# A change to a kernel

A Trainium2 kernel in raw Bass. Each change is traced through the code before it is run; then its result is given, and at the end why.

## The inputs

From the reference program:

~~~python
D_MODEL = 1024
BATCH = 1
SEQ = 128
DEPTH = 1
DEC_BATCH = 1
DEC_SEQ = 512
PAST_LEN = 128
GRID_W = 64
RMS_EPS = 1e-6
S5_WIDTH = D_MODEL // 2
S5_GROUP = 16
S5_GROUPS = S5_WIDTH // S5_GROUP
S5_STATE = 64
HG_HEADS = 4
HG_DK = 128
HG_DV = (D_MODEL // 2) // HG_HEADS
HG_WIDTH = HG_HEADS * HG_DV
HG_KW = HG_HEADS * HG_DK
HG_CHUNK = 64
N_EXPERTS = 16
N_GROUPS = 4
EXPERTS_PER_GROUP = N_EXPERTS // N_GROUPS
TOP_K = 2
D_FF = D_MODEL
MOE_BLOCK = 128
IN_COLS = S5_WIDTH + 3 * HG_KW + 2 * HG_WIDTH + 2 * D_MODEL
IN_SPLITS = (S5_WIDTH, S5_WIDTH + HG_KW, S5_WIDTH + 2 * HG_KW, S5_WIDTH + 3 * HG_KW,
             S5_WIDTH + 3 * HG_KW + HG_WIDTH, S5_WIDTH + 3 * HG_KW + 2 * HG_WIDTH,
             S5_WIDTH + 3 * HG_KW + 2 * HG_WIDTH + D_MODEL)
kernel_name = 'hybrid_s5_hgrn2_moe_diffusion_step'
~~~

The reference program's inputs, by name, type and shape:

~~~text
x_prompt: float32 [1, 128, 1024]
x_sample: float32 [1, 512, 1024]
state_s5_re: float32 [1, 1, 2, 32, 64]
state_s5_im: float32 [1, 1, 2, 32, 64]
state_hg: float32 [1, 1, 2, 4, 128, 128]
c: float32 [1, 1024]
c_ctx: float32 [1024]
w_ada: float32 [1, 1024, 6144]
b_ada: float32 [1, 6144]
norm1_w: float32 [1, 1024]
norm2_w: float32 [1, 1024]
w_in: float32 [1, 1024, 5120]
s5_lam_re: float32 [1, 2, 32, 64]
s5_lam_im: float32 [1, 2, 32, 64]
s5_log_step: float32 [1, 2, 32]
s5_b_re: float32 [1, 32, 64, 16]
s5_b_im: float32 [1, 32, 64, 16]
s5_c_re: float32 [1, 32, 16, 64]
s5_c_im: float32 [1, 32, 16, 64]
s5_d: float32 [1, 32, 16]
s5_w_glu: float32 [1, 512, 512]
s5_b_glu: float32 [1, 512]
hg_lb_logits: float32 [1, 2, 512]
hg_norm_w: float32 [1, 512]
w_br_s5: float32 [1, 512, 1024]
w_br_hg: float32 [1, 512, 1024]
w_out: float32 [1, 1024, 1024]
router_w: float32 [1024, 16]
router_b: float32 [16]
moe_w_gate: float32 [1, 16, 1024, 1024]
moe_w_up: float32 [1, 16, 1024, 1024]
moe_w_down: float32 [1, 16, 1024, 1024]
norm_f_w: float32 [1024]
~~~

## The kernel

This version passes the check below. Parts that the changes do not touch are left out, as marked.

~~~python
import numpy as np
import concourse.bass as bass
from concourse import mybir
from contextlib import ExitStack
F32 = mybir.dt.float32
I32 = mybir.dt.int32
U8 = mybir.dt.uint8
ALU = mybir.AluOpType
ACT = mybir.ActivationFunctionType
AX = mybir.AxisListType
P = 128
D = 1024
KD = D // P
SAMPLE = 512
PROMPT = 128
TOK = SAMPLE + PROMPT
HALF = TOK // 2
CH = TOK // P
SCH = SAMPLE // P
EPS = 1e-6
BLK = 8
NB = TOK // BLK
SB = SAMPLE // BLK
PB = PROMPT // BLK
GROUPS, STATE, GC = 32, 64, 16
PAIRS = GROUPS // 2
# ... lines 27 to 30 left out
HEADS = 4
# ... lines 32 to 34 left out
MB = 64
OVER = (2 * TOK - EXPERTS) // MB
NBLK = EXPERTS + OVER
X_ROWS = (NBLK + 2) * MB
# ... lines 39 to 48 stand in the diff
SMALL = {}
_at = 0
for _name, _n in (("lam_re", 32), ("lam_im", 32), ("log_step", 32), ("b_re", 256), ("b_im", 256), ("c_re", 256),
                  ("c_im", 256), ("h0", 64), ("cvec", 16), ("b_ada", 48), ("norm1", 8), ("norm2", 8),
                  ("lb_logits", 8), ("hg_norm", 4), ("b_glu", 4), ("s5_d", 8), ("router_b", 16),
                  ("pos_row", 32), ("pos_col", 256), ("id16", 16), ("count", 48)):
# ... lines 55 to 60 left out
def hybrid_step(nc, x_t, x_rows, pos_rows, small, const, masks, stream, w_out, norm_f, hg_state, router_w,
                w_gate, w_up, w_down, y_rows, s5_new, hg_new):
    ctx = ExitStack()
    with ctx:
# ... lines 65 to 68 left out
        def at(name, offset, shape, dt=F32):
            return nc.alloc_sbuf_tensor_at(name, shape, dt, offset=base + offset)
        top = [0]
        def put(name, shape, dt=F32):
            size = 4 if dt != U8 else 1
            for n in shape[1:]:
                size *= n
            here = top[0]
            top[0] = (here + size + 63) // 64 * 64
            return at(name, here, shape, dt)
# ... lines 79 to 96 left out
        sc2 = put("scan_tmp2", [P, 2, SLOT])
        dmat = put("skip_diag", [P, 8, GC])
        small_end = top[0]
        h_t = put("h_t", [P, KD, TOK])
        ring0 = top[0]
        ring = put("weight_ring", [P, RING, KD, P])
        qs0 = top[0]
        q = put("q", [P, HEADS, TOK])
        ff0 = top[0]
        ff = put("f_fwd", [P, HEADS, TOK])
# ... lines 107 to 114 stand in the diff
        uf = put("u_blocks", [P, GROUPS, NB])
        tmp0 = top[0]
        tmp = put("tmp", [P, 2560])
        w0 = top[0]
        wt = put("toeplitz", [P, 4, 8, P])
        end = top[0]
        assert base + end <= nc.sbuf_usable_end, (base + end, nc.sbuf_usable_end)
        x_tt = at("x_t_sb", ff0, [P, KD, TOK])
# ... lines 123 to 131 stand in the diff
        sig_glu = at("glu_gate", tmp0, [P, 2, HALF])
        ys0 = end - 4 * TOK * 4
        y_s5 = at("y_s5", ys0, [P, 4, TOK])
        kf = at("k_fwd", pool0, [P, HEADS, TOK])
        kb = at("k_bwd", pool0 + 10240, [P, HEADS, TOK])
        ex = at("exp_tmp", pool0 + 20480, [P, HEADS, TOK])
        node_x = [at("node_x0", pool0 + 30720, [P, HEADS, TOK]), at("node_x1", pool0 + 40960, [P, HEADS, TOK])]
        att = at("att", pool0 + 51200, [P, CH, HEADS, P])
        kd_t = at("kd_t", pool0 + 51200, [P, CH, HEADS, P])
        st = at("hg_states", pool0 + 61440, [P, 2, CH, HEADS, P])
# ... lines 142 to 151 left out
        a2_row = at("scale2_row", pool0, [P, 2, D])
        b2_row = at("shift2_row", pool0 + 8192, [P, 2, D])
        wo = at("w_out_sb", pool0 + 30720, [P, KD, D])
        xp = at("x_and_pos", pool0 + 63488, [P, 2, 2, D])
        x2 = at("x2", small_end, [P, CH, D])
        g2_row = at("gate2_row", ring0, [P, 2, D])
        nf_row = at("norm_f_row", ring0 + 8192, [P, D])
        g1_row = at("gate1_row", gone, [P, 2, D])
        diag2 = at("row_diag2", ring0 + 12288, [P, 2, 512])
# ... lines 161 to 172 stand in the diff
        rint = at("router_ints", gone + 24 * 320 + 2560, [P, 80], I32)
        rms2 = at("row_rms", gone + 24 * 320 + 2560 + 320, [P, 8 * CH])
        rw = at("router_w_sb", gone + 24 * 320 + 2560 + 512, [P, KD, EXPERTS])
        assert gone + 24 * 320 + 2560 + 512 + 512 <= small_end
        w_slot = [at(f"expert_w{s}", end - (s + 1) * 4096, [P, KD, P]) for s in range(3 * KF)]
# ... lines 178 to 189 left out
        def pair_flat(job):
            n = job % 3
            return ps[:, 2 * n:2 * n + 2, :]
# ... lines 193 to 200 left out
        const_in = sem("const_in")
        masks_in = sem("masks_in")
        tile_in = [sem(f"tile_in{s}") for s in range(RING)]
# ... lines 204 to 221 left out
        mask_ready = sem("mask_ready")
        act_took = sem("act_took")
# ... lines 224 to 226 left out
        for_act = sem("for_act")
# ... lines 228 to 234 left out
        hg0_in = sem("hg0_in")
# ... lines 236 to 255 left out
        f_pos = sem("f_pos")
        f_log = sem("f_log")
# ... lines 258 to 260 left out
        e_sub = sem("e_sub")
        e_exp = sem("e_exp")
        for_dve = sem("for_dve")
# ... lines 264 to 275 left out
        gpre_ready = sem("gpre_ready")
        h_ready = sem("h_ready")
# ... lines 278 to 287 left out
        ada_selected = sem("ada_selected")
        xs_ready = sem("xs_ready")
        g_ready = sem("g_ready")
# ... lines 291 to 298 stand in the diff
        V = {}
        for name, count in (("ada1", 1), ("k", 4), ("ada2", 1), ("kv", 8), ("diag", 5), ("node", 14 * CH + 4), ("o", 5),
                            ("br", 44), ("wo", 10), ("prefix", 1), ("row", 4)):
            V[name] = n
            n += count
# ... lines 304 to 309 left out
        def bc(ap, axis, m):
            shape = list(ap.shape)
            return ap.unsqueeze(axis).broadcast_to(tuple(shape[:axis] + [m] + shape[axis:]))
        ident, ones = con("ident"), con("ones")
        TOTAL, DEST = NBLK, NBLK + 1
        START = DEST + 2 * CH
        EXPERT = START + EXPERTS
        IN_MERGE = 12
# ... lines 318 to 323 stand in the diff
        def squares_job(c):
            return A["head"] + HEAD_JOBS.index(f"S{c}")
        def br_job(q, a):
            return V["br"] + 2 * q + min(q, IN_MERGE) + a
        def row_job(n):
            return br_job(n, 2) if n < IN_MERGE else V["row"] + n - IN_MERGE
        STEPS = [(d, l) for d in range(2) for l in range(LEVELS)]
        RAW1 = (A["ada1a"], A["ada1a"] + 1, A["ada1a"] + 2, A["ada1b"])
        def raw3_job(i):
            return A["fill"] + 2 * i
# ... lines 334 to 343 left out
        def _(sp):
            sp.dma_start(sm[:, :], small).then_inc(small_in, 16)
            sp.dma_start(x_tt[:, :, :], x_t).then_inc(x_in, 16)
            for s in range(RING):
                sp.dma_start(ring[:, s, :, :], stream[s, :, :, :]).then_inc(tile_in[s], 16)
                if s == 1:
                    sp.dma_start(cst[:, :], const).then_inc(const_in, 16)
            sp.dma_start(mask_f[:, :, :], masks).then_inc(masks_in, 16)
            with sp.Fori(1, TILES // RING) as i:
                for s in range(RING):
                    sp.wait_ge(tile_used, i * RING + (s - RING + 1))
                    sp.dma_start(ring[:, s, :, :], stream[bass.ds(i * RING + s, 1), :, :, :]
                                 .rearrange("a p k c -> p (a k) c")).then_inc(tile_in[s], 16)
            for t in range(TILES // RING * RING, TILES):
                sp.wait_ge(tile_used, t - RING + 1)
                sp.dma_start(ring[:, t % RING, :, :], stream[t, :, :, :]).then_inc(tile_in[t % RING], 16)
# ... lines 360 to 373 left out
            for f in range(KF):
                if f == 5:
                    sp.wait_ge(act_took, h2_job("L", CH - 1) + 1)
# ... lines 377 to 402 left out
        def toeplitz(eng, which, loaded):
            for s in which:
                lo = (BLK - 1 - s) * GC
                for r in range(4):
                    eng.dma_start(wt[s * GC:(s + 1) * GC, r, :, :],
                                  kc[r * 32:r * 32 + GC, :, lo:lo + P]).then_inc(loaded, 16)
        ZEROED = 16 * ((X_ROWS + P - 1) // P + (OVER * MB + P - 1) // P - 2)
        @block.gpsimd
        def _(pool):
# ... lines 412 to 417 left out
            nc.gpsimd.tensor_copy(mask[:, :, :], mask_f[:, :, :]).then_inc(mask_ready, 1)
            pool.wait_ge(mask_ready, 1)
            pool.wait_ge(act_took, A["u"] + 4)
            pool.dma_start(u_dram.rearrange("m p s b -> p m (s b)"),
                           u_perm[:, :, :, :].rearrange("p m s b -> p m (s b)")).then_inc(u_stored, 16)
            pool.wait_ge(u_stored, 16)
            u_src = u_dram.rearrange("m p s b -> (m p) s b").rearrange("(g c) s b -> s c g b", c=GC)
            for s in range(BLK):
                pool.dma_start(uf[s * GC:(s + 1) * GC, :, :], u_src[s, :, :, :]).then_inc(u_loaded, 16)
# ... lines 427 to 440 left out
            pool.dma_start(s5_new, xh[:, NB, :]).then_inc(s5_out, 16)
            pool.wait_ge(act_took, A["y"] + 4)
            g_dst = g_dram.rearrange("g c t b -> t c g b")
            for t8 in range(BLK):
                pool.dma_start(g_dst[t8, :, :, :], yg[t8 * GC:(t8 + 1) * GC, :, :]).then_inc(g_stored, 16)
            pool.wait_ge(g_stored, 16 * BLK)
# ... lines 447 to 467 left out
            with pool.Fori(0, NBLK) as i:
                with pool.If(i < blocks):
# ... lines 470 to 472 left out
                    for half in range(2):
                        pool.dma_start(y_sorted[bass.ds(i * MB, MB), 512 * half:512 * half + 512],
                                       y_blk[MB * half:MB * half + MB, :]).then_inc(y_stored, 16)
# ... lines 476 to 485 left out
        def _(act):
# ... lines 487 to 491 left out
            nc.scalar.activation(lt[:, 2, :], par("log_step"), ACT.Exp).then_inc(step_ready, 1)
            act.wait_ge(lb_sub, 1)
            nc.scalar.activation(lb[:, :], lb[:, :], ACT.Exp).then_inc(lb_exp, 1)
            def take(job, out, func, src=None, **kw):
                act.wait_ge(for_act, job + 1)
                nc.scalar.activation(out, pair(job) if src is None else src, func, **kw).then_inc(act_took, 1)
            def take_rows(job, out, count):
                take(job, out[:, 0:count * P], ACT.Copy, pair_flat(job)[:, 0, 0:count * P])
# ... lines 500 to 508 left out
            act.wait_ge(const_in, 16)
            take(A["ss1"], rms[:, :, :], ACT.Sqrt, scale=1.0 / D, bias=eps)
            take_rows(RAW1[3], ada_rows1[3], GRP)
            for k in range(KD):
                act.wait_ge(xs_ready, k + 1)
                for cv, (lo, hi) in enumerate(((0, SAMPLE), (SAMPLE, TOK))):
                    last = nc.scalar.activation(h_t[:, k, lo:hi], x_tt[:, k, lo:hi], ACT.Identity,
                                                bias=mod[:, k, cv:cv + 1])
                last.then_inc(h_ready, 1)
            def halves(ap):
                return ap.rearrange("p (a t) -> p a t", a=2)
            for m in range(4):
                act.wait_ge(for_act, A["u"] + m + 1)
                for a in range(2):
# ... lines 523 to 534 stand in the diff
                job = A["x"] + n
                c0 = d * 32 + ri * PAIRS + 8 * half
                src = pair(job).rearrange("p a (i b) -> p a i b", b=NB)
                act.wait_ge(for_act, job + 1)
                one = src[:, :, :, 0:SB - 1] if d == 0 else src[:, :, :, SB - 1:0:-1]
                two = src[:, :, :, SB:NB] if d == 0 else src[:, :, :, NB - 1:SB - 1:-1]
                nc.scalar.activation(xh[:, 1:SB, c0:c0 + 8].rearrange("p s (a i) -> p a i s", a=2), one, ACT.Copy)
                nc.scalar.activation(xh[:, SB + 1:NB + 1, c0:c0 + 8].rearrange("p s (a i) -> p a i s", a=2), two,
# ... lines 543 to 582 stand in the diff
                if n == CH:
                    act.wait_ge(for_dve, V["kv"] + 4)
                job = A["kt"] + n
                take(job, kd_t[:, c, :, :].rearrange("p h d -> p (h d)"), ACT.Copy, pair_flat(job)[:, 0, :])
            for n in range(len(STEPS)):
                exp_in_place(3 + n)
                if n % 3 == 1 and n < 12:
                    i = n // 3
                    act.wait_ge(for_dve, (V["ada2"] if i == 0 else end_job(i - 1)) + 1)
                    take_rows(raw3_job(i), ada_rows, end_tiles(i))
                elif n % 3 == 0 and n > 0:
                    take(g_job(n // 3 - 1), halves(g_hg[:, n // 3 - 1, :]), ACT.Copy)
            for d in range(2):
                act.wait_ge(e_sub, 17 + d)
                nc.scalar.activation(ex[:, :, :], (ff if d == 0 else fb)[:, :, :], ACT.Exp).then_inc(e_exp, 1)
            act.wait_ge(act_took, g_job(3) + 1)
            nc.scalar.activation(g_hg[:, :, :], g_hg[:, :, :], ACT.Silu).then_inc(g_ready, 1)
            def square_o(c):
                act.wait_ge(for_dve, V["o"] + c + 1)
                nc.scalar.activation(o_sq[:, c % 2, :, :], bank(V["o"] + c).rearrange("p (h t) -> p h t", h=HEADS),
                                     ACT.Square).then_inc(osq_ready, 1)
            def rstd_o(*chunks):
                for c in chunks:
                    if c >= 2:
                        act.wait_ge(dve_took, V["o"] + c - 1)
# ... lines 608 to 610 left out
                for c in chunks:
                    act.wait_ge(act_took, squares_job(c) + 1)
# ... lines 613 to 616 left out
            act.wait_ge(e_exp, 18)
# ... lines 618 to 639 left out
            def take_h2(c):
                job = h2_job("T", c)
                act.wait_ge(for_act, job + 1)
                nc.scalar.activation(h2_t[c][:, :, :].rearrange("p (a k) t -> p a k t", a=2),
                                     pair_flat(job).rearrange("p a (k t) -> p a k t", t=P), ACT.Copy)\
                    .then_inc(act_took, 1)
# ... lines 646 to 663 left out
            act.wait_ge(act_took, h2_job("L", CH - 1) + 1)
            nc.scalar.activation(rt[:, 0, :], rt[:, 0, :], ACT.Sigmoid).then_inc(logit_in, 1)
# ... lines 666 to 676 left out
            with act.Fori(0, NBLK) as i:
                with act.If(i < blocks):
                    for f in range(KF):
                        act.wait_ge(gu_done, i * KF + f + 1)
                        nc.scalar.activation(silu[:, f % 2, :], ps[:, f % 2, 0:MB], ACT.Silu).then_inc(silu_ready, 1)
# ... lines 682 to 694 left out
        def _(dve):
            steps = [0]
            vec = nc.vector
            def note(ins):
                steps[0] += 1
                ins.then_inc(dve_step, 1)
            def settle():
                dve.wait_ge(dve_step, steps[0])
# ... lines 703 to 788 left out
            def input_matrices(d):
# ... lines 790 to 801 left out
                vec.tensor_tensor(g_im, g_im, t, ALU.add).then_inc(gpre_ready, 1)
            def vectors(job, j0, count):
                dve.wait_ge(for_dve, job + 1)
                bias = bc(par("b_ada")[:, j0:j0 + count], 2, 2)
                src = bank(job)[:, 0:2 * count].rearrange("p (j v) -> p j v", v=2)
                took(vec.tensor_tensor(mod[:, j0:j0 + count, :], src, bias, ALU.add), job)
            dve.wait_ge(act_took, A["ss1"] + 1)
# ... lines 809 to 818 left out
            dve.wait_ge(for_act, A["ss1"] + 1)
            b_re = par("b_re").rearrange("p (g c) -> p g c", c=GC)
            b_im = par("b_im").rearrange("p (g c) -> p g c", c=GC)
            t256 = tmp[:, 0:PAIRS * GC].rearrange("p (g c) -> p g c", c=GC)
            for d in range(2):
                f_re = bc(fr[:, d * PAIRS:(d + 1) * PAIRS], 2, GC)
                f_im = bc(fi[:, d * PAIRS:(d + 1) * PAIRS], 2, GC)
                o_re = bbar[:, 0, d, 0:PAIRS * GC].rearrange("p (g c) -> p g c", c=GC)
                o_im = bbar[:, 1, d, 0:PAIRS * GC].rearrange("p (g c) -> p g c", c=GC)
                note(vec.tensor_tensor(o_re, f_re, b_re, ALU.mult))
                done(vec.tensor_tensor(t256, f_im, b_im, ALU.mult))
                done(vec.tensor_tensor(o_re, o_re, t256, ALU.subtract))
# ... lines 831 to 843 stand in the diff
                    dve.wait_ge(for_dve, job + 1)
                    src = bank(job).rearrange("p (j d c) -> p j d c", j=2, d=2)
                    cols = kc[:, 4 * (n // 2) + n % 2:4 * (n // 2) + n % 2 + 3:2, :]
                    note(vec.tensor_copy(cols[:, :, 0:P], src[:, :, 1, :]))
                    note(vec.tensor_copy(cols[:, :, P:KW], src[:, :, 0, GC:P]))
                    settle()
                    mid = cols[:, :, P - GC:P]
                    took(vec.tensor_tensor(mid, mid, src[:, :, 0, 0:GC], ALU.add), job)
                vec.tensor_tensor(kc[:, :, P - GC:P], kc[:, :, P - GC:P], dmat[:, :, :], ALU.add).then_inc(kc_ready, 1)
            def output_matrices(d):
                table = pw if d == 0 else pwr
                c_re = bc(par("c_re").rearrange("p (g c) -> p g c", c=GC), 2, BLK + 1)
                c_im = bc(par("c_im").rearrange("p (g c) -> p g c", c=GC), 2, BLK + 1)
                p_re = bc(table[:, :, 0, d * PAIRS:(d + 1) * PAIRS].rearrange("p n g -> p g n"), 3, GC)
                p_im = bc(table[:, :, 1, d * PAIRS:(d + 1) * PAIRS].rearrange("p n g -> p g n"), 3, GC)
                t = tmp[:, 0:PAIRS * (BLK + 1) * GC].rearrange("p (g n c) -> p g n c", g=PAIRS, c=GC)
                m_re, m_im = m_lhs[:, d, 0, :, :, :], m_lhs[:, d, 1, :, :, :]
                note(vec.tensor_tensor(m_re, c_re, p_re, ALU.mult))
                done(vec.tensor_tensor(t, c_im, p_im, ALU.mult))
                done(vec.tensor_tensor(m_re, m_re, t, ALU.subtract))
                note(vec.tensor_tensor(m_im, c_re, p_im, ALU.mult))
# ... lines 865 to 874 stand in the diff
            for i in range(SB - 1):
                if i == K_STEP:
                    take_kernels()
# ... lines 878 to 886 left out
                                           aimp[:, :].rearrange("p (d r g) -> p d r g", d=2, r=2), ALU.mult))
                dve.wait_ge(dve_step, steps[0] - m)
                note(vec.tensor_tensor(t1, t1, h_out, ALU.add))
# ... lines 890 to 910 stand in the diff
                    run = f_all[:, h, :] if d == 0 else f_all[:, h, ::-1]
# ... lines 912 to 918 stand in the diff
                src = g_t[:, m, :].rearrange("p (t b) -> p t b", t=BLK)
                gate = sig_glu[:, :, :].rearrange("p a n -> p (a n)").rearrange("p (t b) -> p t b", t=BLK)
                vec.tensor_tensor(out, src, gate, ALU.mult).then_inc(glu_used, 1)
# ... lines 922 to 925 left out
            for d in range(2):
                f_all, k_all = (ff, kf) if d == 0 else (fb, kb)
                b = f_all[:, :, :].rearrange("p h (c t) -> p (h c) t", t=P)
                far = b[:, :, P - 1:P] if d == 0 else b[:, :, 0:1]
                vec.tensor_tensor(ex[:, :, :].rearrange("p h (c t) -> p (h c) t", t=P),
                                  far.broadcast_to((P, HEADS * CH, P)), b, ALU.subtract).then_inc(e_sub, 1)
# ... lines 932 to 937 stand in the diff
                d, c = divmod(n, 4)
                c = (0, 1, 2, SCH)[c] if d == 0 else (3, 2, 1, SCH)[c]
                job = V["kv"] + n
                dve.wait_ge(for_dve, job + 1)
# ... lines 942 to 951 left out
            dve.wait_ge(for_act, A["kt"] + 10)
            vec.tensor_tensor(node_x[1][:, :, :], kf[:, :, :], kb[:, :, :], ALU.add).then_inc(diag_ready, 1)
            def take_diag():
                for c in range(CH):
                    job = V["diag"] + c
                    dve.wait_ge(for_dve, job + 1)
                    took(vec.tensor_tensor(att[:, c, :, :], bank(job).rearrange("p (h t) -> p h t", h=HEADS),
                                           bc(ident, 1, HEADS), ALU.mult), job)
            def take_nodes(s):
                d, l = STEPS[s]
                dve.wait_ge(mask_ready, 1)
                half = (P // 2) >> l
# ... lines 964 to 966 left out
                for c in range(CH):
                    job = node_job(s, c)
                    dve.wait_ge(for_dve, job + 1)
# ... lines 970 to 976 left out
            for s, (d, l) in enumerate(STEPS):
                half = (P // 2) >> l
                f_all, k_all = (ff, kf) if d == 0 else (fb, kb)
# ... lines 980 to 990 left out
                two.then_inc(e_sub, 1)
# ... lines 992 to 995 left out
                dve.wait_ge(e_exp, 3 + s)
# ... lines 997 to 1002 left out
            vec.nop().then_inc(e_sub, 1)
            take_nodes(len(STEPS) - 1)
            take_vectors(len(STEPS) - 1)
            dve.wait_ge(dve_took, V["o"])
# ... lines 1007 to 1009 left out
            for d in range(2):
                dve.wait_ge(e_exp, 17 + d)
                vec.tensor_tensor(node_x[d][:, :, :], q[:, :, :], ex[:, :, :], ALU.mult).then_inc(qd_ready, 1)
                dve.wait_ge(qd_ready, d + 1)
                if d == 0:
                    vec.nop().then_inc(e_sub, 1)
            dve.wait_ge(g_ready, 1)
            for c in range(CH):
                job = V["o"] + c
                dve.wait_ge(rstd_ready, c + 1)
                dve.wait_ge(for_dve, job + 1)
# ... lines 1021 to 1035 left out
            def take_row(n):
                job = row_job(n)
                dve.wait_ge(for_dve, job + 1)
                took(vec.tensor_copy(ROWS[n // 4][0][:, n // 2 % 2, 512 * (n % 2):512 * (n % 2) + 512], bank(job)), job)
            make_diag(0)
            for m in range(KD):
                for w in range(2):
                    dve.wait_ge(act_took, gate_job(2 * m + w) + 1)
                    for a in range(2):
                        job = br_job(2 * m + w, a)
                        dve.wait_ge(for_dve, job + 1)
# ... lines 1047 to 1056 left out
            for c in range(CH):
# ... lines 1058 to 1061 left out
                for half in range(2):
                    job = V["wo"] + 2 * c + half
                    cols = slice(512 * half, 512 * half + 512)
                    dve.wait_ge(for_dve, job + 1)
# ... lines 1066 to 1103 left out
            dve.wait_ge(for_dve, job + 1)
# ... lines 1105 to 1120 left out
            done(vec.tensor_tensor(over, bc(ov, 2, more), bc(par("count")[:, 1:1 + more], 1, EXPERTS), ALU.is_gt))
# ... lines 1122 to 1194 left out
        def _(pe):
            mm = nc.tensor.matmul
            def act_bank(job):
                if job >= 3:
                    pe.wait_ge(act_took, job - 2)
            def dve_bank(job):
                if job >= 2:
                    pe.wait_ge(dve_took, job - 1)
            owed = [0]
            def free_tiles(n=1):
                owed[0] += n
            def first(ins):
                if owed[0]:
                    ins.then_inc(tile_used, owed[0])
                    owed[0] = 0
            def tile(t):
                pe.wait_ge(tile_in[t % RING], 16 * (t // RING + 1))
                return ring[:, t % RING, :, :]
            def project(job, t, used=1, by_row=False):
                act_bank(job)
                w = tile(t)
                for k in range(KD):
                    if by_row:
                        pe.wait_ge(h_ready, k + 1)
                    for a in range(2):
                        last = mm(pair(job)[:, a, :], w[:, k, :], h_t[:, k, a * HALF:(a + 1) * HALF],
                                  start=(k == 0), stop=(k == KD - 1))
                        if k == 0 and a == 0:
                            first(last)
                last.then_inc(for_act, 1)
                free_tiles(used)
            def half_project(job, t, a, used=1):
# ... lines 1227 to 1233 left out
                if a == 1:
                    last.then_inc(for_act, 1)
                    free_tiles(used)
            def ada(job, t0, count):
                act_bank(job)
                for j in range(count):
                    w = tile(t0 + j)
                    for k in range(KD):
                        rows = slice(32 * (k % 4), 32 * (k % 4) + 32)
                        last = mm(pair_flat(job)[rows, 0, j * P:(j + 1) * P], csil[:, k, :], w[:, k, :],
                                  start=(k < 4), stop=(k >= 4))
                        if k == 0:
                            first(last)
                    free_tiles()
                last.then_inc(for_act, 1)
            def select(job, raw, rows, j0, count):
                pe.wait_ge(act_took, raw + 1)
                for j in range(count):
                    last = mm(bank(job)[:, 2 * (j0 + j):2 * (j0 + j) + 2], rows[:, j * P:(j + 1) * P],
                              con("select"), start=True, stop=True)
                return last
            def head_squares(c):
# ... lines 1256 to 1258 left out
                nc.tensor.matmul(pair_flat(job)[:, 0, :], ones, o_sq[:, c % 2, :, :].rearrange("p h t -> p (h t)"),
                                 start=True, stop=True).then_inc(for_act, 1)
            def outputs(c):
# ... lines 1262 to 1270 left out
                last.then_inc(for_dve, 1)
            def gate(n, halves=(0, 1)):
# ... lines 1273 to 1279 left out
            pe.wait_ge(const_in, 16)
            pe.wait_ge(sq_ready, 1)
            for k in range(KD):
                for a in range(2):
                    last = mm(pair(A["ss1"])[:, a, :], ones, x_sq[:, k, a * HALF:(a + 1) * HALF], start=(k == 0),
                              stop=(k == KD - 1))
                    if k == 0 and a == 0:
                        first(last)
            last.then_inc(for_act, 1)
            ada(RAW1[3], T_ADA1 + GRP * 3, GRP)
            dve_bank(V["ada1"])
            for i in range(4):
                last = select(V["ada1"], RAW1[i], ada_rows1[i], GRP * i, GRP)
            last.then_inc(for_dve, 1)
# ... lines 1294 to 1300 stand in the diff
                pe.wait_ge(gpre_ready, d + 1)
                act_bank(job)
                for i in range(8):
                    last = nc.tensor.transpose(pair_flat(job)[:, i // 4, (i % 4) * P:(i % 4) * P + P],
                                               gpre[d][:, ri, 8 * half + i, :, :].rearrange("p s c -> p (s c)"), ident)
                last.then_inc(for_act, 1)
            pe.wait_ge(u_loaded, 16 * BLK)
            pe.wait_ge(act_took, A["gt"] + 8)
            for n in range(8):
                d, ri, half = n // 4, n // 2 % 2, n % 2
                job = A["x"] + n
                act_bank(job)
                for i in range(8):
# ... lines 1314 to 1324 stand in the diff
                dve_bank(job)
                g2 = n % 2
                for jj in range(2):
                    j = 4 * (n // 2) + 2 * jj + g2
                    rows = slice(g2 * STATE, (g2 + 1) * STATE)
                    for d in range(2):
                        for r in range(4):
                            pr = 4 * (j // 2) + r
                            for ri in range(2):
                                last = mm(bank(job)[32 * r:32 * r + 32, (2 * jj + d) * P:(2 * jj + d + 1) * P],
                                          bbar[rows, ri, d, pr * GC:pr * GC + 32],
                                          m_lhs[rows, d, ri, pr, d:d + BLK, :].rearrange("p t c -> p (t c)"),
                                          start=(ri == 0), stop=(ri == 1))
                                if ri == 0:
# ... lines 1339 to 1359 stand in the diff
                job = A["y"] + n
                act_bank(job)
                for i in range(4):
                    for g2 in range(2):
                        last = mm(pair(job)[:, g2, i * NB:(i + 1) * NB], wt[:, i, 2 * n + g2, :],
                                  uf[:, 2 * (4 * n + i) + g2, :], start=(i == 0), stop=False, skip_group_check=True)
                        if i == 0 and g2 == 0:
                            first(last)
                for i in range(4):
                    pr = 4 * n + i
                    for ri in range(2):
                        for d in range(2):
                            col = d * 32 + ri * PAIRS + pr
                            for lo, hi in ((0, NB),) if d == 0 else ((0, SB), (SB, NB)):
                                for g2 in range(2):
                                    rows = slice(g2 * STATE, (g2 + 1) * STATE)
                                    lhs = m_lhs[rows, d, ri, pr, 1 - d:1 - d + BLK, :].rearrange("p t c -> p (t c)")
                                    if d == 0:
                                        rhs = xh[rows, 0:NB, col]
                                    elif lo == 0:
                                        rhs = xh[rows, SB - 1::-1, col]
                                    else:
                                        rhs = xh[rows, NB - 1:SB - 1:-1, col]
# ... lines 1383 to 1396 stand in the diff
                act_bank(job)
                w = tile(T_GLU + m // 2)
                for k in range(4):
                    for a in range(2):
                        last = mm(pair(job)[:, a, :], w[:, 4 * (m % 2) + k, :], g_t[:, k, a * HALF:(a + 1) * HALF],
                                  start=(k == 0), stop=(k == 3))
                        if k == 0 and a == 0:
# ... lines 1404 to 1409 stand in the diff
                    job = A["kt"] + d * CH + c
                    act_bank(job)
                    for h in range(HEADS):
                        last = nc.tensor.transpose(pair_flat(job)[:, 0, h * P:(h + 1) * P],
                                                   node_x[d][:, h, c * P:(c + 1) * P], ident)
                        if h == 0:
                            first(last)
                    last.then_inc(for_act, 1)
                pe.wait_ge(act_took, A["kt"] + (d + 1) * CH)
                for n, c in enumerate((0, 1, 2, SCH) if d == 0 else (3, 2, 1, SCH)):
# ... lines 1420 to 1424 left out
                    last.then_inc(for_dve, 1)
            pe.wait_ge(diag_ready, 1)
            for c in range(CH):
# ... lines 1428 to 1432 left out
                last.then_inc(for_dve, 1)
            for s in range(len(STEPS)):
                pe.wait_ge(node_ready, s + 1)
                x = node_x[s % 2]
                for c in range(CH):
# ... lines 1438 to 1444 left out
                    last.then_inc(for_dve, 1)
                i = s // 3
                if i < 4:
# ... lines 1448 to 1452 left out
                    if s % 3 == 1:
                        dve_bank(end_job(i))
                        select(end_job(i), raw3_job(i), ada_rows, 0, end_tiles(i)).then_inc(for_dve, 1)
# ... lines 1456 to 1475 left out
            def spread(n):
# ... lines 1477 to 1479 left out
                mm(bank(job), ones, (diag if n < IN_MERGE else diag2)[:, n % 2, :], start=True, stop=True).then_inc(for_dve, 1)
            pe.wait_ge(y_s5_ready, 1)
            for m in range(KD):
                for w in range(2):
# ... lines 1484 to 1489 left out
                    for a in range(2):
# ... lines 1491 to 1497 left out
                        last.then_inc(for_dve, 1)
# ... lines 1499 to 1501 left out
            pe.wait_ge(for_dve, br_job(15, 1) + 1)
            pe.nop().then_inc(tile_used, owed[0])
            def turn_h2(c):
# ... lines 1505 to 1510 left out
                last.then_inc(for_act, 1)
            def logits(c):
                job = h2_job("L", c)
                act_bank(job)
                pe.wait_ge(act_took, h2_job("T", c) + 1)
# ... lines 1516 to 1518 left out
                last.then_inc(for_act, 1)
# ... lines 1520 to 1522 left out
            for c in range(CH):
                for half in range(2):
# ... lines 1525 to 1529 left out
                    last.then_inc(for_dve, 1)
# ... lines 1531 to 1546 left out
            mm(bank(job)[:, 80:160], ones, rt[:, 5, :], start=True, stop=True).then_inc(for_dve, 1)
# ... lines 1548 to 1604 left out
def _constants():
# ... lines 1606 to 1618 left out
    for l in range(LEVELS):
        half = (P // 2) >> l
# ... lines 1621 to 1630 left out
        return np.concatenate([np.sin(ang), np.cos(ang)], axis=-1).astype(np.float32)
# ... lines 1632 to 1634 left out
def kernel(**inputs):
# ... lines 1636 to 1646 left out
    def fill(name, x):
        at, n = SMALL[name]
# ... lines 1649 to 1670 left out
    fill("router_b", a["router_b"][None, :])
    fill("pos_row", row.T.reshape(4, P, 8).transpose(1, 0, 2).reshape(P, 32))
    fill("pos_col", col.T.reshape(4, P, 64).transpose(1, 0, 2).reshape(P, 256))
    fill("id16", np.tile(np.concatenate([np.eye(GC), np.zeros((GC, GC))]), (4, 1)))
    fill("count", np.arange(48)[None, :])
    ada = _tiles(a["w_ada"][0], 48)
    w_in = _tiles(a["w_in"][0], 40)
    glu = _tiles(a["s5_w_glu"][0], 4)
    glu = glu.reshape(2, 2, P, 4, P).transpose(0, 2, 1, 3, 4).reshape(2, P, KD, P)
# ... lines 1680 to 1686 stand in the diff
        "x_t": x_all.T.reshape(KD, P, TOK).transpose(1, 0, 2),
        "x_rows": x_all.reshape(CH, P, D),
        "pos_rows": full.reshape(SCH, P, D),
        "small": small,
        "const": cst,
        "masks": masks,
        "stream": stream,
# ... lines 1694 to 1717 left out
~~~

## The check

Each version is built for the chip and then run in the instruction-level simulator with its race detector on. The run must end, and the outputs must be finite and agree with the reference within bounds. A version can fail by a data race, a semaphore race, a deadlock, NaN or inf, wrong values, a read of memory that it has not written, or a refusal by the build. The simulator fills memory that was never written with NaN and refuses most reads of bytes that still belong to an earlier tile.

## Change 1, to the kernel above

~~~diff
--- before.py
+++ after.py
@@ -39,10 +39,11 @@
 Y_ROWS = NBLK * MB
 DFF = 1024
 KF = DFF // P
-T_ADA1, T_U, T_Q, T_FF, T_FB, T_V, T_ADA2, T_GLU, T_FILL, T_MERGE = 0, 16, 20, 24, 28, 32, 36, 54, 56, 74
+T_ADA1, T_U, T_V, T_FF, T_FB, T_GLU, T_ADA2, T_FILL, T_MERGE = 0, 16, 20, 24, 28, 34, 38, 56, 74
+T_Q = (32, 33, 36, 37)
 TILES = T_MERGE + 3 * KD
 RING = 6
-ADA_MID = T_GLU - T_ADA2
+ADA_MID = T_FILL - T_ADA2
 ADA_END = 48 - 16 - ADA_MID
 GRP = 4
 K_STEP = 10
@@ -107,8 +108,7 @@
         fb = put("f_bwd", [P, HEADS, TOK])
         v = put("v", [P, CH, 512])
         pool0 = top[0]
-        gt = put("g_lhs", [P, 2, 2, PAIRS, P])
-        put("output_matrices_rest", [P, 1024])
+        m_lhs = put("m_lhs", [P, 2, 2, PAIRS, BLK + 1, GC])
         xh0 = top[0]
         xh = put("block_states", [P, NB + 1, SLOT])
         uf0 = top[0]
@@ -123,9 +123,9 @@
         x_sq = at("x_squared", uf0, [P, KD, TOK])
         mask_f = at("masks_f32", ff0 + 20480, [P, 2 * LEVELS, P])
         rms = at("rms", qs0, [P, 2, HALF])
-        u_perm = at("u_permuted", w0, [P, 4, BLK, NB])
-        gpre = [at("g_pre0", xh0, [P, 2, PAIRS, BLK, GC]), at("g_pre1", ff0, [P, 2, PAIRS, BLK, GC])]
-        m_lhs = at("m_lhs", pool0, [P, 2, 2, PAIRS, BLK + 1, GC])
+        u_perm = at("u_permuted", uf0, [P, 4, BLK, NB])
+        gpre = [at("g_pre0", w0, [P, 2, PAIRS, BLK, GC]), at("g_pre1", ff0, [P, 2, PAIRS, BLK, GC])]
+        gt = [at("g_lhs0", w0, [P, 2, PAIRS, P]), at("g_lhs1", ff0, [P, 2, PAIRS, P])]
         kc = at("kernels", tmp0, [P, 8, KW])
         yg = at("s5_out", tmp0, [P, GROUPS, NB])
         g_t = at("gelu_t", uf0, [P, 4, TOK])
@@ -161,12 +161,12 @@
         h2 = at("h2", qs0 + 20480, [P, CH, D])
         h2_t = [at(f"h2_t{c}", ring0 + 12288 + 4096 * c if c < 3 else pool0 + 16384 + 4096 * (c - 3), [P, KD, P])
                 for c in range(CH)]
-        zero = at("zero", w0, [P, 512])
+        zero = at("zero", end, [P, 512])
         w_diag = at("weight_diag", ring0 + 16384, [P, 2 * CH, P])
         ada_rows = at("ada_rows", end, [P, GRP * P])
         assert base + end + 2048 <= nc.sbuf_usable_end
         ada_rows1 = [at(f"ada_rows1_{i}", pool0 + 2048 * i, [P, GRP * P]) for i in range(4)]
-        ada_rows2 = [at(f"ada_rows2_{i}", w0 + 2048 * i, [P, GRP * P]) for i in range(3)]
+        ada_rows2 = [at(f"ada_rows2_{i}", pool0 + 51200 + 2048 * i, [P, GRP * P]) for i in range(3)]
         ada_rows2 += [ada_rows, ada_rows2[0]]
         rt = at("router_tiles", gone, [P, 24, CH * EXPERTS])
         rcmp = at("router_compare", gone + 24 * 320, [P, 2, CH * EXPERTS * EPG])
@@ -291,8 +291,8 @@
         prod_ready = sem("prod_ready")
         n = 0
         A = {}
-        for name, count in (("ada1a", 3), ("ss1", 1), ("ada1b", 1), ("u", 4), ("q", 4), ("gt", 8), ("x", 8), ("ff", 4), ("fb", 4), ("v", 5),
-                            ("y", 4), ("ada2", 5), ("glu", 4), ("kt", 10), ("fill", 8), ("head", 9), ("gate", 12), ("h2t", 10)):
+        for name, count in (("ada1a", 3), ("ss1", 1), ("ada1b", 1), ("u", 4), ("v", 5), ("gt", 8), ("x", 8), ("ff", 4), ("fb_a", 2),
+                            ("y", 4), ("fb_b", 2), ("q_a", 2), ("glu", 4), ("q_b", 2), ("ada2", 5), ("kt", 10), ("fill", 8), ("head", 9), ("gate", 12), ("h2t", 10)):
             A[name] = n
             n += count
         n = 0
@@ -318,6 +318,10 @@
         H2_JOBS = "T0 T1 L0 T2 L1 T3 L2 T4 L3 L4".split()
         def h2_job(kind, c):
             return A["h2t"] + H2_JOBS.index(kind + str(c))
+        def fb_job(m):
+            return A["fb_a"] + m if m < 2 else A["fb_b"] + m - 2
+        def q_job(m):
+            return A["q_a"] + m if m < 2 else A["q_b"] + m - 2
         HEAD_JOBS = "G0 S0 S1 G1 S2 S3 G2 S4 G3".split()
         def gate_job(n):
             return A["head"] + HEAD_JOBS.index(f"G{n}") if n < 4 else A["gate"] + n - 4
@@ -523,12 +527,13 @@
                     last = nc.scalar.activation(u_perm[:, m, :, a * (NB // 2):(a + 1) * (NB // 2)],
                                                 pair(A["u"] + m)[:, a, :].rearrange("p (b s) -> p s b", s=BLK), ACT.Copy)
                 last.then_inc(act_took, 1)
-            for m in range(4):
-                take(A["q"] + m, halves(q[:, m, :]), ACT.Silu)
+            act.wait_ge(mask_ready, 1)
+            for c in range(CH):
+                take(A["v"] + c, v[:, c, :], ACT.Copy, pair_flat(A["v"] + c)[:, 0, :])
             for n in range(8):
                 d, ri, half = n // 4, n // 2 % 2, n % 2
                 job = A["gt"] + n
-                take(job, gt[:, d, ri, 8 * half:8 * half + 8, :].rearrange("p (a i) c -> p a (i c)", a=2), ACT.Copy,
+                take(job, gt[d][:, ri, 8 * half:8 * half + 8, :].rearrange("p (a i) c -> p a (i c)", a=2), ACT.Copy,
                      pair_flat(job))
             for n in range(8):
                 d, ri, half = n // 4, n // 2 % 2, n % 2
@@ -543,40 +548,48 @@
                                      ACT.Copy).then_inc(act_took, 1)
             for m in range(4):
                 take(A["ff"] + m, halves(ff[:, m, :]), ACT.Sigmoid)
-            for m in range(4):
-                take(A["fb"] + m, halves(fb[:, m, :]), ACT.Sigmoid)
-            act.wait_ge(mask_ready, 1)
-            for c in range(CH):
-                take(A["v"] + c, v[:, c, :], ACT.Copy, pair_flat(A["v"] + c)[:, 0, :])
+            def take_fb(m):
+                take(fb_job(m), halves(fb[:, m, :]), ACT.Sigmoid)
+            def take_q(m):
+                take(q_job(m), halves(q[:, m, :]), ACT.Silu)
+            def take_logs(d):
+                act.wait_ge(f_pos, d + 1)
+                nc.scalar.activation((ff if d == 0 else fb)[:, :, :], (ff if d == 0 else fb)[:, :, :], ACT.Ln)
+                nc.scalar.activation(ex[:, :, :], ex[:, :, :], ACT.Ln).then_inc(f_log, 1)
+            def exp_in_place(n):
+                act.wait_ge(e_sub, n)
+                nc.scalar.activation(ex[:, :, :], ex[:, :, :], ACT.Exp).then_inc(e_exp, 1)
+            take_fb(0)
+            take_fb(1)
             act.wait_ge(w_loaded, 16 * 4 * BLK)
             for n in range(4):
                 take(A["y"] + n, yg[:, 8 * n:8 * n + 8, :].rearrange("p (i a) b -> p a i b", a=2),
                      ACT.Gelu_apprx_tanh, pair(A["y"] + n).rearrange("p a (i b) -> p a i b", b=NB))
-            for d in range(2):
-                f_all = ff if d == 0 else fb
-                for i in range(2 * d, 2 * d + 2):
-                    take_rows(A["ada2"] + i, ada_rows2[i], GRP)
-                act.wait_ge(f_pos, d + 1)
-                nc.scalar.activation(f_all[:, :, :], f_all[:, :, :], ACT.Ln)
-                nc.scalar.activation(ex[:, :, :], ex[:, :, :], ACT.Ln).then_inc(f_log, 1)
-            act.wait_ge(ada_selected, 1)
-            take_rows(A["ada2"] + 4, ada_rows2[4], ADA_MID - 4 * GRP)
+            take_fb(2)
+            take_fb(3)
+            take_logs(0)
+            take_q(0)
+            take_q(1)
+            take_logs(1)
             act.wait_ge(g_loaded, 16)
             for m in range(4):
                 if m >= 1:
                     act.wait_ge(glu_used, m)
                 take(A["glu"] + m, sig_glu[:, :, :], ACT.Sigmoid, bias=par("b_glu")[:, m:m + 1])
+            exp_in_place(1)
+            take_q(2)
+            exp_in_place(2)
+            take_q(3)
+            for i in range(4):
+                take_rows(A["ada2"] + i, ada_rows2[i], GRP)
+            act.wait_ge(ada_selected, 1)
+            take_rows(A["ada2"] + 4, ada_rows2[4], ADA_MID - 4 * GRP)
             act.wait_ge(b_ready, 2)
             for d in range(2):
                 f_all = ff if d == 0 else fb
                 at_end = f_all[:, :, :].rearrange("p h (c t) -> p h c t", t=P)[:, :, :, P - 1 if d == 0 else 0]
                 last = nc.scalar.activation(dec[:, d, :, :], at_end, ACT.Exp)
             last.then_inc(dec_ready, 1)
-            def exp_in_place(n):
-                act.wait_ge(e_sub, n)
-                nc.scalar.activation(ex[:, :, :], ex[:, :, :], ACT.Exp).then_inc(e_exp, 1)
-            exp_in_place(1)
-            exp_in_place(2)
             act.wait_ge(y_s5_ready, 1)
             for n in range(10):
                 d, c = divmod(n, CH)
@@ -831,13 +844,11 @@
                 note(vec.tensor_tensor(o_im, f_re, b_im, ALU.mult))
                 done(vec.tensor_tensor(t256, f_im, b_re, ALU.mult))
                 done(vec.tensor_tensor(o_im, o_im, t256, ALU.add))
-            dve.wait_ge(h_ready, KD)
             input_matrices(0)
             dve.wait_ge(gpre_ready, 1)
+            dve.wait_ge(h_ready, KD)
             input_matrices(1)
             done(vec.tensor_tensor(dmat[:, :, :], bc(par("s5_d"), 2, GC), bc(par("id16"), 1, 8), ALU.mult))
-            dve.wait_ge(act_took, A["q"] + 4)
-            note(vec.tensor_scalar(q[:, :, :], q[:, :, :], float(P) ** -0.5, None, ALU.mult))
             def take_kernels():
                 for n in range(4):
                     job = V["k"] + n
@@ -865,10 +876,9 @@
                 done(vec.tensor_tensor(t, c_im, p_re, ALU.mult))
                 vec.scalar_tensor_tensor(m_im, t, -1.0, m_im, ALU.mult, ALU.subtract).then_inc(m_ready, 1)
                 dve.wait_ge(m_ready, d + 1)
-            dve.wait_ge(for_act, A["gt"] + 8)
             note(vec.tensor_copy(xh[:, 0, :], par("h0")))
             done(vec.memset(xh[:, SB, :], 0.0))
-            dve.wait_ge(for_act, A["x"] + 8)
+            dve.wait_ge(gpre_ready, 2)
             for d in range(2):
                 output_matrices(d)
             dve.wait_ge(act_took, A["x"] + 8)
@@ -890,21 +900,20 @@
                 settle()
                 done(vec.tensor_tensor(h_out, t1, t2, ALU.add))
             vec.nop().then_inc(scan_done, 1)
-            dve.wait_ge(act_took, A["fb"] + 4)
-            for d in range(2):
+            def bound_below(d):
                 f_all = ff if d == 0 else fb
                 for h in range(HEADS):
                     j = d * HEADS + h
                     note(vec.tensor_scalar(f_all[:, h, :], f_all[:, h, :], lb1[:, j:j + 1], lb[:, j:j + 1], ALU.mult,
                                            ALU.add))
-            settle()
-            dve.wait_ge(for_act, A["y"] + 4)
-            dve.wait_ge(const_in, 16)
-            for d in range(2):
+                settle()
+            def start_logs(d):
                 f_all, k_all = (ff, kf) if d == 0 else (fb, kb)
                 note(vec.tensor_scalar(k_all[:, :, :], f_all[:, :, :], -1.0, 1.0, ALU.mult, ALU.add))
                 done(vec.tensor_scalar(ex[:, :, :], f_all[:, :, :], TINY, 1.0 / TINY, ALU.min, ALU.mult))
                 vec.tensor_scalar(f_all[:, :, :], f_all[:, :, :], TINY, None, ALU.max).then_inc(f_pos, 1)
+            def sum_logs(d):
+                f_all = ff if d == 0 else fb
                 dve.wait_ge(f_log, d + 1)
                 done(vec.tensor_tensor(f_all[:, :, :], f_all[:, :, :], ex[:, :, :], ALU.add))
                 for h in range(HEADS):
@@ -912,7 +921,16 @@
                     keep = con("reset_f") if d == 0 else con("reset_b")[:, ::-1]
                     last = vec.tensor_tensor_scan(run, keep, run, 0.0, ALU.mult, ALU.add)
                 last.then_inc(b_ready, 1)
-            vectors(V["ada2"], 16, ADA_MID)
+            dve.wait_ge(act_took, A["ff"] + 4)
+            bound_below(0)
+            dve.wait_ge(for_act, A["y"] + 4)
+            dve.wait_ge(const_in, 16)
+            start_logs(0)
+            dve.wait_ge(act_took, fb_job(3) + 1)
+            bound_below(1)
+            sum_logs(0)
+            start_logs(1)
+            sum_logs(1)
             for m in range(4):
                 dve.wait_ge(act_took, A["glu"] + m + 1)
                 out = y_s5[:, m, :].rearrange("p (b t) -> p t b", t=BLK)
@@ -932,6 +950,9 @@
                 dve.wait_ge(e_exp, d + 1)
                 vec.tensor_tensor(node_x[d][:, :, :], k_all[:, :, :], ex[:, :, :], ALU.mult).then_inc(kd_ready, 1)
                 dve.wait_ge(kd_ready, d + 1)
+            dve.wait_ge(act_took, q_job(3) + 1)
+            note(vec.tensor_scalar(q[:, :, :], q[:, :, :], float(P) ** -0.5, None, ALU.mult))
+            vectors(V["ada2"], 16, ADA_MID)
             dve.wait_ge(hg0_in, 32)
             dve.wait_ge(dec_ready, 1)
             for n in range(8):
@@ -1294,7 +1315,19 @@
             for m in range(4):
                 project(A["u"] + m, T_U + m, by_row=(m == 0))
             for m in range(4):
-                project(A["q"] + m, T_Q + m)
+                tile(T_V + m)
+            slots = [(T_V + m) % RING for m in range(4)]
+            for c in range(CH):
+                job = A["v"] + c
+                act_bank(job)
+                for m in range(4):
+                    for k in range(KD):
+                        last = mm(pair_flat(job)[:, 0, m * P:(m + 1) * P], h_t[:, k, c * P:(c + 1) * P],
+                                  ring[:, slots[m], k, :], start=(k == 0), stop=(k == KD - 1))
+                        if k == 0:
+                            first(last)
+                last.then_inc(for_act, 1)
+            free_tiles(4)
             for n in range(8):
                 d, ri, half = n // 4, n // 2 % 2, n % 2
                 job = A["gt"] + n
@@ -1314,11 +1347,9 @@
                     pr = 8 * half + i
                     for g2 in range(2):
                         last = mm(pair(job)[g2 * STATE:(g2 + 1) * STATE, i // 4, (i % 4) * NB:(i % 4 + 1) * NB],
-                                  gt[:, d, ri, pr, g2 * STATE:(g2 + 1) * STATE], uf[:, 2 * pr + g2, :], start=True,
+                                  gt[d][:, ri, pr, g2 * STATE:(g2 + 1) * STATE], uf[:, 2 * pr + g2, :], start=True,
                                   stop=True)
                 last.then_inc(for_act, 1)
-            for m in range(4):
-                project(A["ff"] + m, T_FF + m)
             pe.wait_ge(m_ready, 2)
             for n in range(4):
                 job = V["k"] + n
@@ -1339,21 +1370,9 @@
                                     first(last)
                 last.then_inc(for_dve, 1)
             for m in range(4):
-                project(A["fb"] + m, T_FB + m)
-            for m in range(4):
-                tile(T_V + m)
-            slots = [(T_V + m) % RING for m in range(4)]
-            for c in range(CH):
-                job = A["v"] + c
-                act_bank(job)
-                for m in range(4):
-                    for k in range(KD):
-                        last = mm(pair_flat(job)[:, 0, m * P:(m + 1) * P], h_t[:, k, c * P:(c + 1) * P],
-                                  ring[:, slots[m], k, :], start=(k == 0), stop=(k == KD - 1))
-                        if k == 0:
-                            first(last)
-                last.then_inc(for_act, 1)
-            free_tiles(4)
+                project(A["ff"] + m, T_FF + m)
+            for m in range(2):
+                project(fb_job(m), T_FB + m)
             pe.wait_ge(w_loaded, 16 * 4 * BLK)
             pe.wait_ge(scan_done, 1)
             for n in range(4):
@@ -1383,14 +1402,10 @@
                                     last = mm(pair(job)[:, g2, i * NB + lo:i * NB + hi], lhs, rhs, start=False,
                                               stop=(i == 3 and ri == 1 and lo > 0), skip_group_check=True)
                 last.then_inc(for_act, 1)
-            dve_bank(V["ada2"])
-            for i in range(5):
-                ada(A["ada2"] + i, T_ADA2 + GRP * i, min(GRP, ADA_MID - GRP * i))
-                if i >= 1:
-                    last = select(V["ada2"], A["ada2"] + i - 1, ada_rows2[i - 1], GRP * (i - 1), GRP)
-                    if i == 1:
-                        last.then_inc(ada_selected, 1)
-            select(V["ada2"], A["ada2"] + 4, ada_rows2[4], 4 * GRP, ADA_MID - 4 * GRP).then_inc(for_dve, 1)
+            for m in range(2, 4):
+                project(fb_job(m), T_FB + m)
+            for m in range(2):
+                project(q_job(m), T_Q[m])
             pe.wait_ge(g_loaded, 16)
             for m in range(4):
                 job = A["glu"] + m
@@ -1404,6 +1419,16 @@
                             first(last)
                 last.then_inc(for_act, 1)
                 free_tiles(m % 2)
+            for m in range(2, 4):
+                project(q_job(m), T_Q[m])
+            dve_bank(V["ada2"])
+            for i in range(5):
+                ada(A["ada2"] + i, T_ADA2 + GRP * i, min(GRP, ADA_MID - GRP * i))
+                if i >= 1:
+                    last = select(V["ada2"], A["ada2"] + i - 1, ada_rows2[i - 1], GRP * (i - 1), GRP)
+                    if i == 1:
+                        last.then_inc(ada_selected, 1)
+            select(V["ada2"], A["ada2"] + 4, ada_rows2[4], 4 * GRP, ADA_MID - 4 * GRP).then_inc(for_dve, 1)
             for d in range(2):
                 pe.wait_ge(kd_ready, d + 1)
                 for c in range(CH):
@@ -1680,7 +1705,8 @@
     br = np.concatenate([_tiles(a["w_br_s5"][0], KD), _tiles(a["w_br_hg"][0], KD)], axis=2)
     merge = np.stack([w_in[24:32], br, w_in[32:40]], axis=1).reshape(3 * KD, P, KD, P)
     fill_in = [x for i in range(4) for x in (ada[16 + ADA_MID + GRP * i:16 + ADA_MID + GRP * i + GRP], w_in[20 + i:21 + i])]
-    stream = np.concatenate([ada[0:16], w_in[0:20], ada[16:16 + ADA_MID], glu] + fill_in + [merge], axis=0)
+    stream = np.concatenate([ada[0:16], w_in[0:4], w_in[16:20], w_in[8:16], w_in[4:6], glu, w_in[6:8],
+                             ada[16:16 + ADA_MID]] + fill_in + [merge], axis=0)
     def expert_cols(w):
         return np.ascontiguousarray(w.reshape(EXPERTS, KD, P, KF, P).transpose(0, 3, 2, 1, 4))
     ins = {
~~~

### Trace

1. Hunks in order.
 - Tile constants: T_V=20, T_GLU=34, T_ADA2=38, T_Q=(32,33,36,37); ADA_MID=T_FILL-T_ADA2.
 - `m_lhs` gets the space at pool0. `u_perm` moves to uf0. `gpre`/`gt` are split over w0 and ff0. `zero` moves to end, `ada_rows2` to pool0+51200.
 - Job table A is reordered, with `fb_job`/`q_job`.
 - ACT: v first, gt, x, ff, fb 0-1, y, fb 2-3, logs 0, q 0-1, logs 1, glu, exp 1, q 2, exp 2, q 3, ada2.
 - DVE: `h_ready` wait moved, q scaling late, waits before `output_matrices` changed, log work cut into functions, `vectors(ada2)` late.
 - PE: the same reorder. Host: the stream reorder.

2. Stream. ada[0:16] is 0-15, w_in[0:4] 16-19, w_in[16:20] 20-23 (v), w_in[8:16] 24-31 (ff, fb), w_in[4:6] 32-33 (q0, q1), glu 34-35, w_in[6:8] 36-37, ada from 38. ADA_MID=56-38=18, as 54-36 was. 38+18=56=T_FILL. PE consumes in exactly that order: 28, 29, then 30, 31, 32, 33, glu 34-35, q 36, 37, ada 38. Every index agrees.

3. Ring credit. v needs tiles 20-23 together; tile 23 needs `tile_used` >= 18. The first matmul of u job 3 brings it to 19. The first v matmul brings 20, so tiles 24 and 25 load. The four v tiles stay owed until the next `first`, in k job 0 (`if ri == 0:`), giving 24; tile 26 needs 21. The gt and x jobs need no tiles. No stall.

4. Job numbers. Table order after x: ff, fb_a, y, fb_b, q_a, glu, q_b, ada2, kt. ACT takes and PE produces in that order, so `act_took` >= job+1 means that job. `fb_job(3)+1` is fb_b+2, `q_job(3)+1` is q_b+2. `act_bank` waits job-2 over three bank pairs; total count is 4+4+2+2+2+2+5+5 for the same jobs as before. Correct.

5. Bytes from pool0. m_lhs is 2*2*16*9*16*4=36864, equal to the old 32768+4096, so no growth. If SLOT is 64 (the slot columns reach 63), xh is 36864..57600, uf 57600..67840, tmp to 78080, wt 78080..94464=end.

6. `u_perm` on top of uf: could loading uf destroy it? Pool stores u_perm, then `pool.wait_ge(u_stored, 16)`, then loads uf. The full 16 means the data landed, per the Trainium skill's DMA page. x_sq also starts at uf0; ACT writes u_perm after `for_act` of u, and PE read x_sq for ss1 earlier. u_perm is 10240 bytes and stays out of tmp.

7. `gt[d]` on top of `gpre[d]`: both 16384 bytes, 128 elements per pair. Job n transposes pairs 8*half..+7 of ri; ACT writes those same bytes after `for_act` n. Job n+1 reads other pairs. For n=0: bytes 0..4095; n=1: 4096..8191; n=7: the last eighth of ff0's. In place is safe.

8. `gpre[1]` at ff0 covers x_tt. ACT reads x_tt to form h_t. `dve.wait_ge(h_ready, KD)` stands before `input_matrices(1)`, so that is closed. `gpre[0]` at w0 does not touch x_tt, and u_perm left w0. The body of `input_matrices` is partly left out; its temporaries are not shown.

9. m_lhs against earlier tenants. ada_rows1 sits at pool0..8192. Its readers are the ada1 selects; h_t needs `mod`, so `h_ready` 8 implies ada1 was taken, before `output_matrices`. gt is no longer there, so dropping the x+8 wait loses nothing. For xh, the removed gt+8 wait protected gpre0, now gone; ACT writes slots 1..63 and 65..80 while DVE writes 0 and 64. Disjoint.

10. gt[0] against wt. Toeplitz DMAs read kc, ready only after the k jobs, which follow all x jobs on PE; the skill says matmuls complete in program order. gt[1] against ff/fb: the ff projections follow x on PE, and ACT waits `for_act` for them. gt[1] ends 16384 past ff0, short of v, so early v takes cannot hit it. v does cover mask_f, and `act.wait_ge(mask_ready, 1)` precedes the v takes.

11. Log phase. `start_logs(0)` writes kf, ex over m_lhs after `for_act` y+4. DVE: bound 0, start 0, wait fb3, bound 1, sum 0, start 1, sum 1. ACT: fb 2, fb 3, logs 0, q 0-1, logs 1. Does start 1 rewrite ex while live? sum 0 waits `f_log` 1 and its add is a `done`, so ex was read. Each `bound_below` settles. No cycle: fb3 needs nothing of DVE beyond `scan_done`, and `f_pos` 1 precedes the fb3 wait.

12. PE puts k jobs before ff. k job 2 (V number 3) waits `dve_took` 2, so DVE must reach `take_kernels` at i=10. That needs `act_took` x+8, and x is already issued. No cycle.

13. glu and exp. ACT glu m waits `glu_used` m, incremented by DVE after sum 1, which needs `f_log` 2, already given. `exp_in_place(1)` needs e_sub 1 after glu; q 2 needs PE only; exp 2 needs e_sub 2 after `e_exp` 1; q 3 follows. DVE then waits for q 3, and next for ada2, whose takes follow q 3 on ACT. kv jobs follow on both sides. All satisfiable. Whether DVE waits on `b_ready` before e_sub lies in left-out lines 922-925, which the change leaves alone.

14. q scaling. All four takes are waited for. Its readers are node steps and products after the kv loop, and matmuls after `diag_ready`, a later DVE instruction on a strict FIFO queue. rms at qs0 is used long before. V numbering ada1, k, ada2, kv is kept: kv 1 waits `dve_took` 6, which vectors supplies first.

15. `ada_rows2` at 51200..57344 lies over xh slots up to 79; slot 80, sent by the `s5_new` DMA, begins at 57344. No overlap. PE's y reads are over. node_x1 ends at 51200. kd_t covers it later, after `for_act` kt, behind the selects on PE. `ada_rows2[4]` reuses slot 0 after `ada_selected`.

16. `zero` at end shares bytes with `ada_rows`, written at ada2 job 3. Space is covered by the existing assert on end+2048. The memset and DMAs reading zero are left out, so their order against that take cannot be checked. At w0 the old zero shared bytes with u_perm, wt, ada_rows2 and st, which points to a short lifetime before the wt load; the new place first has a rival at ada2.

17. Weighing: every printed chain closes. The riskiest access is `gpre[1]`/`gt[1]` over x_tt, closed by `dve.wait_ge(h_ready, KD)` placed before `input_matrices(1)`. The remaining doubt is an unseen reader of `zero` or an unseen alias at w0, which would be a race. The forecast is a pass.

Verdict before the run: it passes the check (chance of passing: 76 in 100).

### Result

The version passed the check. It also gave the right result on a Trainium2 chip.

## Why change 1 passed

A near version failed with a data race:

~~~text
RaceCondition: Single-core race (core 0)
WRITE(ada_rows2_0_132) without proper synchronization with prior op WRITE(hg_states_100) that updates hg0_in to 32, but this WRITE only waited on hg0_in >= 0. The prior op is SDMA packets on SWDGE queue 0 (qPoolDynamic) engines 0,1,2,3,4,5,6,7,8,9,10,11,12,13,14,15 (#81 on engine 0).
Prior Instruction I-548 :  PL DMACopy out=[dt.float32@hg_states_100_set+4096:[[5120, 128], [128, 4], [1, 128]]] in=[dt.float32@in_hg_state_set+65536:[[128, 128], [16384, 4], [1, 128]]] queue=qPoolDynamic mode=Copy oob_is_err=True cce_op=AluOpType.bypass single_packet=False ant_dge_precooked=False  update:S[hg0_in]+=16
[cut]
~~~

From that version to this one:

~~~diff
--- before.py
+++ after.py
@@ -167,5 +167,5 @@
         assert base + end + 2048 <= nc.sbuf_usable_end
         ada_rows1 = [at(f"ada_rows1_{i}", pool0 + 2048 * i, [P, GRP * P]) for i in range(4)]
-        ada_rows2 = [at(f"ada_rows2_{i}", w0 + 2048 * i, [P, GRP * P]) for i in range(3)]
+        ada_rows2 = [at(f"ada_rows2_{i}", pool0 + 51200 + 2048 * i, [P, GRP * P]) for i in range(3)]
         ada_rows2 += [ada_rows, ada_rows2[0]]
         rt = at("router_tiles", gone, [P, 24, CH * EXPERTS])
~~~

The fragile place is `ada_rows2`. The diff takes the ada2 `take_rows` calls, which stood before, between and after the two log passes on ACT, and puts them all after `take_q(3)`.

By then Pool may be loading the HGRN2 state into `st`, which starts at pool0+61440 and is 20480 bytes, so it ends at 81920. With SLOT = 64 (not printed), w0 is pool0+78080. The near version's `ada_rows2_0` therefore took 78080 to 80128.

The message's DMA writes `hg_states` from element 4096, 512 elements per partition, which is bytes 77824 to 79872. The two overlap, and the ACT write "only waited on hg0_in >= 0".

The line `pool0 + 51200 + 2048 * i` puts the three buffers at 51200 to 57344. That is below `st`, above `node_x1`, and just below slot 80 of `xh`, which `s5_new` reads at 57344. `kd_t` takes those bytes only after the selects.

In the kernel before the change, the takes for the first four ada2 jobs stood ahead of the second `f_log` increment, and the fifth, which writes `ada_rows2_0` again, stood after it but ahead of the glu takes. Likely the load waited on something later than all five; its wait is left out. The rule, that an ACT write over bytes that a DMA writes needs synchronization with it, comes from the message.

The trace in hindsight. The forecast was right. Step 15 decided the place concerned: it cleared 51200 to 57344 against `xh` slot 80, `node_x1` and `kd_t`. It did not name `st`, whose start at 61440 leaves the range free, nor Pool's state load. Step 16 noticed that w0 bytes belong to `st`, but only for `zero`.

Step 4 is false in "4+4+2+2+2+2+5+5 for the same jobs": that makes 26, while the q, ff, fb, v, y, ada2 and glu jobs make 30, both before and after. The job order it checked still agrees. Step 7 is false in "the last eighth of ff0's": each job writes 4096 of the 16384 bytes of `gt[d]`, so job 7 writes the last quarter. Its conclusion stands, since each job still writes only the bytes it transposed.

Step 17's riskiest access, `gpre[1]` over `x_tt`, is not what the near run exposed. Steps 8, 13 and 16 leaned on left-out lines; the pass settles their doubts about unseen aliases and the order of `zero` in the simulator.

To carry over. When writes to an aliased scratch buffer are moved later on their engine, compare its byte range with every tensor whose load may have begun by the new point, including DMA loads on another queue.
